# A change to a kernel

A Trainium2 kernel in raw Bass. Each change is traced through the code before it is run; then its result is given, and at the end why.

## The inputs

From the reference program:

~~~python
D_MODEL = 1024
BATCH = 1
SEQ = 256
DEPTH = 1
N_META = 16
BLOCK_Q = 128
EPS = 1e-6
MLA_HEADS = 8
MLA_Q_RANK = 256
MLA_KV_RANK = 256
MLA_NOPE_DIM = 64
MLA_ROPE_DIM = 32
MLA_V_DIM = 64
MLA_QK_DIM = MLA_NOPE_DIM + MLA_ROPE_DIM
ROPE_THETA = 10000.0
DIFF_HEADS = 4
DIFF_HEAD_DIM = 64
DIFF_V_DIM = 2 * DIFF_HEAD_DIM
DIFF_QK_WIDTH = DIFF_HEADS * 2 * DIFF_HEAD_DIM
DIFF_V_WIDTH = DIFF_HEADS * DIFF_V_DIM
NUM_BUCKETS = 32
MAX_DISTANCE = 128
_S1 = MLA_Q_RANK
_S2 = _S1 + MLA_KV_RANK
_S3 = _S2 + MLA_ROPE_DIM
_S4 = _S3 + DIFF_QK_WIDTH
_S5 = _S4 + DIFF_QK_WIDTH
IN_WIDTH = _S5 + DIFF_V_WIDTH
IN_SPLITS = (_S1, _S2, _S3, _S4, _S5)
MIX_WIDTH = MLA_HEADS * MLA_V_DIM + DIFF_V_WIDTH
PEER_HEADS = 8
PEER_N_KEYS = 128
PEER_N_EXPERTS = PEER_N_KEYS * PEER_N_KEYS
PEER_TOPK = 16
PEER_QUERY_DIM = 256
PEER_SUBKEY_DIM = PEER_QUERY_DIM // 2
PEER_CHUNK = 128
MEM_LEN = 256
HEAD_DIM = 64
CONV_CH = D_MODEL // 4
MOBA_WIDTH = D_MODEL // 2
GLA_WIDTH = D_MODEL // 4
def setup_inputs(seed=0):
    out = dict(first_inputs(seed))
    for name, value in second_inputs(seed + 1).items():
        if name != "x":
            out[name + "_2"] = value
    return out
def setup_inputs(seed=0):
    import zlib
    import numpy as np
    out = dict(_drawn_inputs(seed))
    spreads = {}
    factors = {'mla_q_norm': 5.27,
     'mla_kv_norm': 4.521,
     'mla_qk_norm_q': 5.222,
     'mla_qk_norm_k': 5.171,
     'sc_conv_b_2': 6.914,
     'gla_b_gate_2': 8.0,
     'gla_norm_g_2': 4.787,
     'norm_xattn_g_2': 8.0,
     'norm_mem_g_2': 8.0,
     'ffn_conv_b_2': 27.752,
     'norm_ffn_g_2': 8.0}
    for name, (base, spread) in spreads.items():
        noise = np.random.default_rng([zlib.crc32(name.encode()), seed]).standard_normal(out[name].shape)
        drawn = base * np.exp(spread * noise) if base else spread * noise
        out[name] = __import__('jax').numpy.asarray(drawn.astype(out[name].dtype))
    for name, factor in factors.items():
        out[name] = (out[name] * factor).astype(out[name].dtype)
    return out
~~~

## The kernel

This version passes the check below. Parts that the changes do not touch are left out, as marked.

~~~python
from contextlib import ExitStack
import math
import numpy as np
import concourse.bass as bass
from concourse import mybir
F32 = mybir.dt.float32
F32R = mybir.dt.float32r
BF16 = mybir.dt.bfloat16
U32 = mybir.dt.uint32
ALU = mybir.AluOpType
ACT = mybir.ActivationFunctionType
AX = mybir.AxisListType
P = 128
D = 1024
KT = D // P
NQ = 256
N_META = 16
# ... lines 18 to 20 left out
RING = 4
LOADS_AHEAD = RING + 2
QK, NOPE, ROPE, HEADS = 96, 64, 32, 8
DH = 4
# ... lines 25 to 27 left out
LINE = FAR + NQ + 1
PH, NKEYS, TOPK = 8, 128, 16
# ... lines 30 to 32 left out
MH, GH, GDK, GDV, CHUNK = 8, 4, 32, 64, 64
# ... lines 34 to 41 left out
B_EARLY = B_QUERY + 4 * PH
B_BESIDE = B_QUERY + 2 * PH + EARLY - EARLY_G
B_V = B_QUERY + 2 * PH + EARLY
# ... lines 45 to 57 stand in the diff
                  ("xattn", 8), ("mem", 8), ("ffn2", 8), ("cw", 6 * FT), ("cb", 2 * FT), ("final", 8)):
    PARAMS[_name] = (sum(n for _, n in PARAMS.values()), _n)
# ... lines 60 to 80 left out
class At:
    def __init__(self, first, i=0, stride=0):
        self.first, self.i, self.stride = first, i, stride
    def plus(self, k):
        return At(self.first + k, self.i, self.stride)
    def mod(self, m):
        assert self.stride % m == 0
        return self.first % m
    def div(self, m):
        assert self.stride % m == 0
        return self.value(self.first // m, self.stride // m)
    def value(self, first=None, stride=None):
        first = self.first if first is None else first
        stride = self.stride if stride is None else stride
        return first + self.i * stride if stride else first
def build(nc, dram):
    ctx = ExitStack()
    with ctx:
# ... lines 99 to 101 left out
        def sem(name):
            if name not in sems:
                sems[name] = ctx.enter_context(nc.semaphore(name))
            return sems[name]
# ... lines 106 to 108 left out
        x_op = sb("x_op", [P, 2, KT * NK], F32R)
# ... lines 110 to 120 left out
        with nc.sbuf_tensor("before_first", [P, 22272], F32):
            with nc.sbuf_tensor("first_op", [P, 2, KT, NQ], F32R) as first_op:
# ... lines 123 to 127 left out
        ps = ctx.enter_context(nc.psum_tensor("ps", [P, 8, 512], F32))
# ... lines 129 to 138 left out
        sq = area(KT * NK)
        xf = area(KT * NK)
# ... lines 141 to 145 left out
        probs_t = area(2, 2 * NQ)
# ... lines 147 to 197 left out
        o_diff = proj.rearrange("p a b -> p (a b)")[:, 0:DH * NQ].rearrange("p (a b) -> p a b", a=DH)
# ... lines 199 to 212 left out
        soft = area(2, PH, TOPK)
# ... lines 214 to 219 left out
        proj2 = area(25, NQ)
        conv_u = area(2, NQ)
        conv_y = area(2, NQ)
# ... lines 223 to 239 left out
        y_gla = area(2, NQ)
# ... lines 241 to 260 left out
        def pcol(name, k=0, rows=P):
            return par[0:rows, PARAMS[name][0] + k:PARAMS[name][0] + k + 1]
        def con(name, rows=P, at=None):
# ... lines 264 to 269 left out
        def x_k(part, k, T):
            return x_op[:, part, k * T:(k + 1) * T]
        def x_all(part, T):
            return x_op[:, part, 0:KT * T]
        def flat2(a):
            return a.rearrange("p a b -> p (a b)")
        def banks(a, n):
            return ps[:, a:a + n, :].rearrange("p a b -> p (a b)")
# ... lines 278 to 286 left out
        M_IN2 = M_PEER
        M_OUT2 = M_IN2 + 25
        M_XQ = M_OUT2 + KT
        M_XO = M_XQ + 2
        M_FFN = M_XO + 2
        R_ATTN, R_MEM, R_PEER, R_MIX, R_XATTN, R_FFN, R_FINAL = range(7)
# ... lines 293 to 314 left out
        U_MLA, U_DIFF, U_MOBA, U_X = (0, HEADS, HEADS + 2 * DH, HEADS + 2 * DH + MH)
# ... lines 316 to 323 left out
        def out_tile(kind, h):
            return h // 2 + dict(mla=0, moba=2, xattn=KT - 2)[kind]
# ... lines 326 to 338 left out
            return sum(NQ - first for _, _, first, _ in key_tiles(u))
        def memory_at(j):
# ... lines 341 to 348 stand in the diff
        BEGUN_BANK = (2, 3, 6)
        def out_bank_of(k):
            return BEGUN_BANK[k] if k < BEGUN_OUT else (M_OUT + k) % 2
        def walk(a, b):
            for i in range(a, b + 2):
                yield (i if i < b else None, i - 1 if a <= i - 1 < b else None, i - 2 if i - 2 >= a else None)
# ... lines 355 to 361 left out
        def _(sp):
# ... lines 363 to 368 left out
                    sp.wait_ge(sem("block_used"), n.first - RING + 1)
# ... lines 370 to 378 left out
                    sp.wait_ge(sem("bank_free"), m.value())
# ... lines 380 to 388 left out
            for n in range(RING, B_EARLY + LOADS_AHEAD):
# ... lines 390 to 399 left out
                if RING + 8 <= n < RING + 8 + DH:
                    h = n - RING - 8
                    sp.wait_ge(sem("line_stored"), 32)
                    for t in range(2):
                        start = FAR - N_META - P * t
                        src = skewed[h, start:start + P * (LINE - 1)].rearrange("(p j) -> p j", j=LINE - 1)[:, 0:NK]
# ... lines 406 to 449 left out
        def _(pool):
# ... lines 451 to 456 left out
            def los(a, b):
                for n in range(a, b):
                    if lo_owner(n) == "pool":
                        lo(At(n))
# ... lines 461 to 476 left out
            def normalise(a, b):
                for u in range(a, b):
                    x = units[u]
                    if x["kind"] == "diff" and x["map"] == 1:
                        continue
                    pool.wait_ge(sem("row_inverse"), u + 1)
                    for t in range(2):
                        s = scores_sb[:, u % 3, t, 0:seen(u, t)]
                        ins = pool.tensor_tensor(s, s, row_inv[:, u % 3, t:t + 1].to_broadcast([P, seen(u, t)]), ALU.mult)
                    ins.then_inc(sem("probs_normed"), 1)
# ... lines 487 to 504 left out
            pool.wait_ge(sem("block_used"), UNDIVIDED_IN)
# ... lines 506 to 530 left out
            def even(first, end):
                first += first % 2
                rounds = (end - first) // RING
                with pool.Fori(0, rounds) as i:
                    for j in range(0, RING, 2):
# ... lines 536 to 543 stand in the diff
            pool.wait_ge(sem("x_odd"), KT // 2 * operands(R_XATTN))
            los(B_XO, B_FFN)
            normalise(U_X, U_END)
            los(B_FFN, B_FFN + 2)
            for b in range(2):
                pool.wait_ge(sem("rms_squares"), KT * R_FFN + 4 * b + 4)
                pool.tensor_tensor(sq[:, 4 * b * NQ:(4 * b + 2) * NQ], sq[:, 4 * b * NQ:(4 * b + 2) * NQ],
                                   sq[:, (4 * b + 2) * NQ:(4 * b + 4) * NQ], ALU.add).then_inc(sem("squares_folded"), 1)
            even(B_FFN + 2, N_BLOCKS)
        @block.scalar
        def _(act):
# ... lines 555 to 558 left out
                    act.wait_ge(sem("block_used"), n.plus(1 - RING).value())
                act.activation(w_hi[:, s, :], raw[:, s, :], ACT.Copy).then_inc(sem("hi_done"), 1)
            ahead = [0]
            def his(upto):
                while ahead[0] < min(upto, N_BLOCKS):
                    if lo_owner(ahead[0]):
                        hi(At(ahead[0]))
                    ahead[0] += 1
            def evacuate(n, m, dst, rows=P, T=NQ, scale=1.0):
                act.wait_ge(sem("block_used"), n + 1)
                act.activation(dst, ps[0:rows, m % 2, 0:T], ACT.Copy, scale=scale).then_inc(sem("bank_free"), 1)
# ... lines 570 to 575 left out
                act.activation(rt[:, 0:T], ps[:, bank, 0:T], ACT.Sqrt, scale=1.0 / D, bias=E_MODEL).then_inc(sem("rms_root"), 1)
            def norm_hi(r, T, n, tiles=range(KT)):
                if n:
                    act.wait_ge(sem("block_used"), n)
# ... lines 580 to 582 left out
            def gained_hi(r, gain, tiles):
                for k in tiles:
                    act.activation(x_k(0, k, NQ), res[:, k, :], ACT.Copy, scale=pcol(gain, k)).then_inc(sem("rms_hi"), 1)
# ... lines 586 to 609 left out
                act.wait_ge(sem("block_used"), B_IN + j + 1)
# ... lines 611 to 623 left out
                ins.then_inc(sem("bank_free"), 1)
            def lat_squares(w):
                src, n = ((proj[:, 0:2, N_META:NK], NQ), (proj[:, 2:4, :], NK))[w]
                act.wait_ge(sem("bank_free"), M_IN + 2 * w + 2)
# ... lines 628 to 646 left out
            act.wait_ge(sem("rms_root"), R_ATTN + 1)
# ... lines 648 to 660 left out
            squares(flat2(mem_t[:, :, :]), 0, NQ, KT)
            evacuate_in(5)
            act.wait_ge(sem("q_product"), 1)
# ... lines 664 to 673 stand in the diff
            evacuate_in(8)
            v_out(2)
# ... lines 676 to 680 left out
            act.activation(rk[0:8, 0, :], ps[0:8, 3, 0:NK], ACT.Sqrt, scale=1.0 / QK, bias=E_MODEL[0:8]).then_inc(sem("k_root"), 1)
# ... lines 682 to 698 left out
                    act.wait_ge(sem("block_used"), B_MEM + j + 1)
# ... lines 700 to 707 left out
            def soft(u):
                act.wait_ge(sem("max_ready"), u + 1)
                kind, h = units[u]["kind"], units[u]["head"]
                for t in range(2):
                    n = seen(u, t)
                    s = scores_sb[:, u % 3, t, 0:n]
                    src = ps[:, 2 + 2 * (u % 2) + t, 0:n] if kind == "xattn" else s
                    ins = act.activation(s, src, ACT.Exp, scale=rq[:, 0, t, h:h + 1] if kind == "mla" else 1.0,
                                         bias=row_max[:, u % 3, t:t + 1], accum_out=row_sum[:, u % 3, t:t + 1])
                ins.then_inc(sem("exp_done"), 1)
            def probs_out(u):
                o = units[u]["out"]
                act.wait_ge(sem("probs_turned"), o + 1)
                n = probs_width(u)
                act.activation(probs_t[:, o % 2, 0:n], ps[:, 6, 0:n], ACT.Copy).then_inc(sem("probs_ready"), 1)
            def head_out(u):
# ... lines 724 to 740 stand in the diff
                        soft(s)
                    if o is not None and units[o]["out"] is not None:
                        head_out(o)
                    if p is not None and units[p]["out"] is not None:
                        probs_out(p)
                    if s == U_MOBA - 1:
                        act.activation(eps[:, 5:6], eps[:, 4:5], ACT.Sqrt)
                    if s in MEMORY_AT:
# ... lines 749 to 756 stand in the diff
            act.wait_ge(sem("sub_sum"), 1)
            act.activation(sub_r, ps[0:8, 0, 0:NQ], ACT.Sqrt, scale=1.0 / (P * (1 - LAMBDA_INIT) ** 2),
                           bias=E_SUB[0:8]).then_inc(sem("sub_root"), 1)
            memory_out(3)
            for h in range(DH):
                act.wait_ge(sem("sub_ready"), h + 1)
                act.activation(x_k(0, 4 + h, NQ), xf[:, h * NQ:(h + 1) * NQ], ACT.Copy).then_inc(sem("sub_hi"), 1)
# ... lines 764 to 766 left out
                act.wait_ge(sem("bank_free"), M_OUT + j + 1)
# ... lines 768 to 778 left out
            act.wait_ge(sem("inverse"), 1)
# ... lines 780 to 790 left out
                act.wait_ge(sem("bank_free"), M_QUERY + 2 * c + 2)
                act.activation(a_out[:, c, :], ge[:, c, :], ACT.Gelu).then_inc(sem("undivided_gelu"), 1)
            def early(c, m):
                act.wait_ge(sem("block_used"), m.plus(B_QUERY - M_QUERY + 1).value())
                if c.first >= RING:
                    act.wait_ge(sem(f"early_stored{c.mod(RING)}"), c.div(RING) * 16)
                act.activation(a_out[:, c.mod(RING), :], ps[:, m.mod(2), 0:NQ], ACT.Gelu).then_inc(sem("bank_free"), 1)
            act.wait_ge(sem("bank_free"), M_QUERY + UNDIVIDED)
# ... lines 799 to 808 left out
                    act.wait_ge(sem("soft_in"), 1)
# ... lines 810 to 827 left out
                act.wait_ge(sem("block_used"), d.value(B_PEER + max(2 * d.first, 1), 2 * d.stride))
# ... lines 829 to 843 left out
            act.wait_ge(sem("block_used"), B_IN2 - 3)
# ... lines 845 to 857 left out
            act.wait_ge(sem("block_used"), B_IN2 - 2)
# ... lines 859 to 877 left out
            for n in range(NCH):
                last = csum[:, CHUNK * n + CHUNK - 1:CHUNK * n + CHUNK]
# ... lines 880 to 884 left out
            act.wait_ge(sem("bank_free"), M_IN2 + 7)
            act.activation(flat2(silu_o), flat2(proj2[:, 22:24, :]), ACT.Silu).then_inc(sem("silu_ready"), 1)
            act.wait_ge(sem("gla_turned"), 1)
            act.activation(flat2(v_gla), banks(2, 2)[0:CHUNK, :], ACT.Copy).then_inc(sem("gla_v"), 1)
            act.activation(flat2(kend_t), ps[0:CHUNK, 4, :], ACT.Copy).then_inc(sem("gla_v"), 1)
            his(B_IN2 + 12)
            act.wait_ge(sem("gla_out"), 1)
            act.activation(sq[:, 0:2 * NQ].rearrange("p (a b) -> p a b", a=2), ps[:, 2:4, 0:NQ], ACT.Square
                           ).then_inc(sem("gla_squares"), 1)
            act.activation(o_gla, ps[:, 2:4, 0:NQ], ACT.Copy).then_inc(sem("gla_o"), 1)
# ... lines 895 to 914 stand in the diff
            attention(U_X, U_END, 1)
            his(B_FFN + 2)
            sqrt_table()
            for b in range(2):
                act.wait_ge(sem("bank_free"), M_XO + b + 1)
# ... lines 920 to 927 left out
                    act.wait_ge(sem("bank_free"), p.value(M_FFN + 2 * p.first + half + 1, 2 * p.stride))
# ... lines 929 to 955 left out
            act.wait_ge(sem("bank_free"), M_FFN + 2 * (FT - 1) + 1)
# ... lines 957 to 973 left out
        def _(dve):
            steps = [0]
            def step(ins):
                steps[0] += 1
                ins.then_inc(sem("dve_step"), 1)
                dve.wait_ge(sem("dve_step"), steps[0])
# ... lines 980 to 985 left out
            def los(upto):
                while ahead[0] < min(upto, N_BLOCKS):
                    if lo_owner(ahead[0]) == "dve":
                        lo(At(ahead[0]))
                    ahead[0] += 1
# ... lines 991 to 1002 left out
            def gained_lo(r, gain, tiles=range(KT)):
                for k in tiles:
                    dve.wait_ge(sem("rms_hi"), KT * (operands(r) - 1) + k + 1)
                    dve.scalar_tensor_tensor(out=x_k(1, k, NQ), in0=res[:, k, :], scalar=pcol(gain, k), in1=x_k(0, k, NQ).bitcast(F32),
                                             op0=ALU.mult, op1=ALU.subtract).then_inc(sem("x_odd" if k % 2 else "x_even"), 1)
            def inverse_root(r, T=NQ):
                dve.wait_ge(sem("rms_root"), r + 1)
# ... lines 1010 to 1053 left out
            dve.wait_ge(sem("rms_root"), R_MEM + 1)
# ... lines 1055 to 1060 left out
            dve.wait_ge(sem("bank_free"), M_IN + 5)
# ... lines 1062 to 1105 left out
            def soft_in(u):
# ... lines 1107 to 1109 left out
                src = [ps[:, b + t, 0:seen(u, t)] for t in range(2)]
# ... lines 1111 to 1125 left out
                if x["kind"] == "diff":
                    if u == U_DIFF:
                        dve.wait_ge(sem("bias_ready"), 1)
                    for t in range(2):
                        ins = dve.scalar_tensor_tensor(out=s[t], in0=src[t], scalar=rq[:, 1, t, 2 * h + x["map"]:2 * h + x["map"] + 1],
                                                       in1=bias[:, h, t, 0:seen(u, t)], op0=ALU.mult, op1=ALU.add)
                elif x["kind"] == "moba":
                    rel = con("rel", at=cst2).rearrange("p (t k) -> p t k", t=2)
                    for t in range(2):
                        ins = dve.scalar_tensor_tensor(out=s[t], in0=rel[:, t, 0:seen(u, t)], scalar=2.0 ** (-8.0 * (h + 1) / MH),
# ... lines 1136 to 1145 left out
            def inverse(u):
                x, r = units[u], row_inv[:, u % 3, :]
                dve.wait_ge(sem("exp_done"), u + 1)
                ins = dve.reciprocal(r, row_sum[:, u % 3, :])
                if x["kind"] == "diff" and x["map"] == 1:
                    step(ins)
                    ins = dve.tensor_scalar(r, r, lam[:, 7:8], None, ALU.mult)
                ins.then_inc(sem("row_inverse"), 1)
            def combine(u):
                dve.wait_ge(sem("row_inverse"), u + 1)
                dve.wait_ge(sem("probs_normed"), u)
                for t in range(2):
                    n = seen(u, t)
                    s = scores_sb[:, u % 3, t, 0:n]
                    ins = dve.scalar_tensor_tensor(out=s, in0=s, scalar=row_inv[:, u % 3, t:t + 1], in1=scores_sb[:, (u - 1) % 3, t, 0:n],
                                                   op0=ALU.mult, op1=ALU.add)
                ins.then_inc(sem("probs_normed"), 1)
            def finish(u):
                x, o = units[u], units[u]["out"]
                if o is None or x["kind"] == "diff":
                    return
# ... lines 1167 to 1179 stand in the diff
                    if s is not None and s >= a + begun:
                        soft_in(s)
                    if before is not None:
                        finish(before)
                    if p is not None and p >= a + inverted:
                        inverse(p)
                        if units[p]["kind"] == "diff" and units[p]["map"] == 1:
                            combine(p)
# ... lines 1188 to 1197 stand in the diff
            soft_in(U_MLA)
            for t in range(3):
# ... lines 1200 to 1212 left out
                                  ).then_inc(sem("y_ready"), 1)
            dve.wait_ge(sem("y_hi"), HEADS + DH)
# ... lines 1215 to 1226 left out
                dve.wait_ge(sem("block_used"), n + 1)
                dve.tensor_tensor(dst, ps[:, bank, 0:NQ], src, ALU.add).then_inc(sem("bank_free"), 1)
# ... lines 1229 to 1236 left out
            def undivided(w):
                dst = q_peer[:, w // 2, :] if w % 2 == 0 else ge[:, w // 2, :]
                dve.wait_ge(sem("block_used"), B_QUERY + w + 1)
                dve.tensor_tensor(dst, ps[:, (M_QUERY + w) % 2, 0:NQ], rb[:, 0:NQ], ALU.mult).then_inc(sem("bank_free"), 1)
# ... lines 1241 to 1244 left out
            dve.wait_ge(sem("rms_root"), R_PEER + 1)
            dve.reciprocal(rb[:, 0:NQ], rt[:, 0:NQ]).then_inc(sem("inverse"), 1)
            dve.wait_ge(sem("inverse"), 1)
# ... lines 1248 to 1289 left out
                              ).then_inc(sem("soft_in"), 1)
# ... lines 1291 to 1348 left out
                    dve.wait_ge(sem("block_used"), c.value(n, c.stride if c.first < EARLY else 2 * c.stride))
# ... lines 1350 to 1367 left out
                dve.wait_ge(sem("bank_free"), M_PEER - RING + 1 + c)
# ... lines 1369 to 1384 left out
            dve.wait_ge(sem("block_used"), B_IN2 - 3)
# ... lines 1386 to 1393 left out
                        dve.wait_ge(sem("block_used"), (B_IN2, N_BLOCKS)[r])
# ... lines 1395 to 1402 left out
            def evacuate_in2(j):
                while at_in2[0] <= j:
                    k = at_in2[0]
                    los(B_IN2 + k + 3)
                    tile = IN2_ORDER[k]
                    dve.wait_ge(sem("block_used"), B_IN2 + k + 1)
                    dve.scalar_tensor_tensor(out=proj2[:, tile, :], in0=ps[:, (M_IN2 + k) % 2, 0:NQ],
                                             scalar=0.125 if 6 <= tile < 10 else 1.0, in1=rb[:, 0:NQ], op0=ALU.mult, op1=ALU.mult
                                             ).then_inc(sem("bank_free"), 1)
                    at_in2[0] += 1
# ... lines 1413 to 1424 left out
            dve.wait_ge(sem("bank_free"), M_IN2 + 3)
# ... lines 1426 to 1437 left out
            for n in range(NCH - 1):
                dve.wait_ge(sem("gla_update"), n + 1)
                step(dve.tensor_tensor(upd[:, n, :], ps[:, 2 + n % 2, 0:256], con("gblk", at=cst2), ALU.mult))
                ins = dve.scalar_tensor_tensor(out=state[:, n + 1, :], in0=state[:, n, :], scalar=decay[:, n:n + 1],
# ... lines 1442 to 1452 left out
            for t in range(2):
                step(dve.reciprocal(acc_sb[:, NQ * t:NQ * (t + 1)], acc_sb[:, NQ * t:NQ * (t + 1)]))
                evacuate_in2(13 + t)
            dve.wait_ge(sem("gla_o"), 1)
            step(dve.scalar_tensor_tensor(out=flat2(y_gla), in0=flat2(o_gla), scalar=pcol("gla"), in1=acc_sb[:, 0:512],
# ... lines 1458 to 1488 stand in the diff
                dve.wait_ge(sem("block_used"), B_XQ + j + 1)
                dve.scalar_tensor_tensor(out=q_x[:, j, :], in0=ps[:, (M_XQ + j) % 2, 0:NQ], scalar=0.125, in1=rb[:, 0:NQ],
                                         op0=ALU.mult, op1=ALU.mult).then_inc(sem("bank_free"), 1)
# ... lines 1492 to 1494 left out
            for b in range(2):
                dve.wait_ge(sem("block_used"), B_XO + b + 1)
                four = flat2(res[:, 4 * b:4 * b + 4, :])
                dve.tensor_tensor(four, banks(2 + 2 * b, 2), four, ALU.add).then_inc(sem("bank_free"), 1)
                los(B_FFN + 1)
                dve.wait_ge(sem("bank_free"), M_XO + b + 1)
# ... lines 1501 to 1505 left out
                dve.wait_ge(sem("block_used"), p.value(done, 3 * p.stride))
                dve.tensor_tensor(up_out[:, half, p.mod(2), :], ps[:, half, 0:NQ], rb[:, 0:NQ], ALU.mult
                                  ).then_inc(sem("bank_free"), 1)
# ... lines 1509 to 1528 left out
                    dve.wait_ge(sem("block_used"), used)
# ... lines 1530 to 1562 left out
            dve.wait_ge(sem("block_used"), N_BLOCKS - 3)
            dve.tensor_tensor(up_out[:, 1, 1, :], ps[:, 0, 0:NQ], rb[:, 0:NQ], ALU.mult).then_inc(sem("bank_free"), 1)
            dve.wait_ge(sem("tap_done"), 2 * (FT - 1) + 1)
            for back, done in ((1, "conv_step"), (2, "conv_done")):
                dve.scalar_tensor_tensor(out=conv_g[:, 1, back:NQ], in0=up_out[:, 1, 1, 0:NQ - back],
                                         scalar=pcol("cw", 6 * (FT - 1) + 5 - back), in1=conv_g[:, 1, back:NQ],
                                         op0=ALU.mult, op1=ALU.add).then_inc(sem(done), 1)
# ... lines 1570 to 1576 left out
        def _(pe):
            def parts(s, wa, wb, k_hi, k_lo):
# ... lines 1579 to 1586 stand in the diff
                for k in tiles:
# ... lines 1588 to 1594 stand in the diff
                return (sem("bank_free"), m - 1) if m >= 2 else None
            def projections(n, m, count, T=NQ, ready=None):
                for j in range(count):
                    project(At(n + j), (m + j) % 2, T, bank_free(m + j), ready if j == 0 else None)
# ... lines 1599 to 1603 left out
            def norm(r, T, bank=2):
                for k in range(KT):
# ... lines 1606 to 1614 stand in the diff
                pe.wait_ge(sem("rms_squares"), KT * (r + 1))
                pe.matmul(ps[:, 2, 0:NQ], ones[:, :], sq[:, (KT - 1) * NQ:KT * NQ], start=False, stop=True
                          ).then_inc(sem("rms_sum"), 1)
# ... lines 1618 to 1648 left out
                mm.then_inc(sem("block_used"), 1)
# ... lines 1650 to 1700 left out
            pe.wait_ge(sem("in_squares"), 5)
            for k in range(2):
# ... lines 1703 to 1711 stand in the diff
            values(2)
            project_in(9)
            pe.wait_ge(sem("q_squares"), 1)
# ... lines 1715 to 1741 left out
            pe.wait_ge(sem("bank_free"), M_IN + 13)
# ... lines 1743 to 1772 left out
                        mm.then_inc(sem("block_used"), 1)
# ... lines 1774 to 1780 left out
            def scores(u):
                x = units[u]
                h, b = x["head"], 2 + 2 * (u % 2)
                if u >= 2:
                    pe.wait_ge(sem("exp_done" if units[u - 2]["kind"] == "xattn" else "scores_read"), u - 1)
                for t in range(2):
                    c, n = slice(P * t, P * t + P), seen(u, t)
                    half = slice(64 * (h % 2), 64 * (h % 2) + 64)
                    if x["kind"] == "mla":
                        q, k = q_full[:, h, c], k_full[:, h, 0:n]
                    elif x["kind"] == "diff":
# ... lines 1792 to 1805 stand in the diff
                    return
                pe.wait_ge(sem("probs_normed"), u + 1)
# ... lines 1808 to 1814 left out
            def weigh(u):
# ... lines 1816 to 1823 left out
                for t, key, first, at in key_tiles(u):
                    if x["kind"] == "mla":
                        v = v_mla[:, t, pair]
                    elif x["kind"] == "diff":
                        v = v_diff[:, t, P * h:P * h + P]
                    elif x["kind"] == "moba":
# ... lines 1830 to 1836 stand in the diff
                pe.wait_ge(sem("sub_squares"), h + 1)
                mm = pe.matmul(ps[0:8, 0, 0:NQ], pair_in[:, 6 - 2 * h:14 - 2 * h], sq[:, h * NQ:(h + 1) * NQ],
# ... lines 1839 to 1841 left out
            def out_begun(j, tiles):
                if j == 2 and tiles[0] == 0:
                    pe.wait_ge(sem("probs_ready"), HEADS + DH)
                project(At(B_OUT + j), out_bank_of(j), NQ, None, None, tiles)
            def attention(a, b, begun, fill=None):
# ... lines 1847 to 1854 stand in the diff
                        out_begun(0, range(3, 4))
                        out_begun(1, range(0, 2))
                    if o is not None:
                        weigh(o)
                        if units[o]["kind"] == "diff" and units[o]["out"] is not None and units[o]["head"]:
                            sub_sum(units[o]["head"] - 1)
                    if b == U_MOBA and p in LAST_MEMORY[1]:
                        memory(3, LAST_MEMORY[1][p])
                    if b == U_MOBA and p == b - 1:
                        pe.wait_ge(sem("scores_read"), b)
                        pe.wait_ge(sem("y_ready"), HEADS)
                        out_begun(0, range(0, 3))
                    if p in ENTRY_WARM:
                        keep_warm(ENTRY_WARM[p], 0)
                    if p is not None:
                        turn(p)
                    if s in MEMORY_AT:
                        memory(MEMORY_AT.index(s))
            scores(U_MLA)
            pe.wait_ge(sem("bank_free"), M_OUT)
# ... lines 1875 to 1895 left out
                        (lambda k: (sem("y_ready"), HEADS // 2 + k + 1)) if j == 0 else None, range(KT // 2, KT))
# ... lines 1897 to 1899 left out
                project(At(B_OUT + j), out_bank_of(j), NQ, (sem("bank_free"), M_OUT + j - 1))
# ... lines 1901 to 1910 left out
                pe.wait_ge(sem("bank_free"), M_QUERY + 2 * j + 1)
# ... lines 1912 to 1924 left out
            last = B_BESIDE - B_EARLY - 1
# ... lines 1926 to 1946 left out
                    project(At(B_BESIDE + j, i, RING), m.mod(2), NQ, (sem("bank_free"), m.plus(-1).value()))
# ... lines 1948 to 1959 left out
                mm.then_inc(sem("block_used"), 1)
# ... lines 1961 to 1968 left out
                mm.then_inc(sem("block_used"), 1)
# ... lines 1970 to 1997 left out
            pe.wait_ge(sem("bank_free"), M_PEER)
# ... lines 1999 to 2009 left out
            def project_in2(j, count=1):
                projections(B_IN2 + j, M_IN2 + j, count, NQ, operand(R_MIX) if j == 0 else None)
# ... lines 2012 to 2063 left out
            spread(4, con("blk64", at=cst2), sq, 2 * NQ).then_inc(sem("gla_sum"), 1)
            project_in2(11)
            pe.wait_ge(sem("bank_free"), M_IN2 + 11)
            for t in range(2):
# ... lines 2068 to 2091 stand in the diff
            pe.wait_ge(sem("kv_back"), 16)
            scores(U_X)
            scores(U_X + 1)
            project(At(B_XQ + 1), (M_XQ + 1) % 2, NQ, None, None, range(KT // 2, KT))
            pe.wait_ge(sem("bank_free"), M_XO)
            def cross_out(b, k, tiles=range(4)):
# ... lines 2098 to 2100 left out
                for f in tiles:
                    a = (2 * f + k) * P
                    for j, (w, x) in enumerate(parts(n.mod(RING), a, a + P, x_k(0, KT - 2 + k, NQ), x_k(1, KT - 2 + k, NQ))):
                        mm = pe.matmul(ps[:, 2 + 2 * b + f // 2, (f % 2) * NQ:(f % 2 + 1) * NQ], w, x,
# ... lines 2105 to 2111 stand in the diff
            cross_out(1, 0)
            pe.wait_ge(sem("y_ready"), HEADS + DH + MH + XH)
# ... lines 2114 to 2116 left out
            def up(p, n):
                for half in range(2):
                    free = (sem("bank_free"), p.value(M_FFN + 2 * p.first - 1 + half, 2 * p.stride)) if p.first else None
# ... lines 2120 to 2287 left out
~~~

## The check

Each version is built for the chip and then run in the instruction-level simulator with its race detector on. The run must end, and the outputs must be finite and agree with the reference within bounds. A version can fail by a data race, a semaphore race, a deadlock, NaN or inf, wrong values, a read of memory that it has not written, or a refusal by the build. The simulator fills memory that was never written with NaN and refuses most reads of bytes that still belong to an earlier tile.

## Change 1, to the kernel above

~~~diff
--- before.py
+++ after.py
@@ -45,13 +45,14 @@
 B_PEER = B_V + EARLY
 B_IN2 = B_PEER + 2 * (NKEYS - EARLY)
 B_OUT2 = B_IN2 + 25
+B_FILL = B_OUT2 - 8
 B_XQ = B_OUT2 + KT
 B_XO = B_XQ + 2
 B_FFN = B_XO + 2
 N_BLOCKS = B_FFN + 3 * FT - 1
 HALF = FF - P * (FT - 1)
 assert HALF == P // 2 and FT % 4 == 2
-IN2_ORDER = [24, 18, 19, 20, 21, 22, 23, 14, 15, 16, 17, 0, 1, 2, 3, 4, 5, 6, 10, 7, 11, 8, 12, 9, 13]
+IN2_ORDER = [24, 18, 19, 20, 21, 22, 23, 14, 15, 16, 17, 6, 10, 7, 11, 2, 8, 12, 3, 9, 13, 4, 5, 0, 1]
 PARAMS = {}
 for _name, _n in (("attn", 8), ("qn", 2), ("kvn", 2), ("qkq", 1), ("qkk", 1), ("tail", 1), ("qkp", 2), ("dq", 1), ("dk", 1), ("lam", 4),
                   ("subln", 1), ("ffn", 8), ("mix", 8), ("scw", 6), ("scb", 2), ("gate_b", 1), ("gla", 1),
@@ -341,8 +342,12 @@
             return ps[:, 0, NQ:2 * NQ] if j == 3 else ps[:, 0, 0:NQ]
         def sub_rows(h):
             return ps[:, 4 + h // 2, (h % 2) * NQ:(h % 2 + 1) * NQ]
-        def out_bank(o):
-            return 7 if o % 2 == 0 else 1
+        def out_at(o, rows=slice(0, P), first=0):
+            if 0 <= o - HEADS - DH < MH:
+                return ps[rows, 7, (o % 2) * NQ + first:(o % 2 + 1) * NQ]
+            return ps[rows, 7 if o % 2 == 0 else 1, first:NQ]
+        def y_k(kind, part, k):
+            return first_op[:, part, k, :] if kind == "moba" else x_k(part, k, NQ)
         def outputs_read(o):
             return min(o - 1, HEADS) if o <= HEADS + DH else o - 1
         BEGUN_OUT = 3
@@ -536,8 +541,10 @@
                         lo(At(first + j, i, RING))
                 los(first + RING * rounds, end)
             even(B_V + 2, B_IN2 + 2)
-            even(B_IN2 + 2, B_OUT2 + 2)
-            normalise(U_MOBA, U_X)
+            even(B_IN2 + 2, B_FILL + 2)
+            for i in range(MH):
+                los(B_FILL + 2 + i, B_FILL + 3 + i)
+                normalise(U_MOBA + i, U_MOBA + i + 1)
             pool_at[0] = B_OUT2 + 2
             add_squares(R_XATTN, B_OUT2)
             los(pool_at[0], B_XO)
@@ -664,10 +671,10 @@
             act.wait_ge(sem("heads_zero"), 1)
             act.activation(flat2(q_mla), banks(4, 4)[0:QK, :], ACT.Copy, scale=pcol("qkq", rows=QK))
             act.activation(flat2(rope_p), banks(4, 4)[QK:P, :], ACT.Copy).then_inc(sem("q_raw"), 1)
-            act.activation(xf[0:QK, 0:HEADS * NQ], banks(4, 4)[0:QK, :], ACT.Square).then_inc(sem("q_squares"), 1)
             act.wait_ge(sem("rms_sum"), R_MEM + 1)
             act.activation(mem_rt, ps[:, 3, 0:NQ], ACT.Sqrt, scale=1.0 / D, bias=E_MODEL).then_inc(sem("rms_root"), 1)
             evacuate_in(6)
+            act.activation(xf[0:QK, 0:HEADS * NQ], banks(4, 4)[0:QK, :], ACT.Square).then_inc(sem("q_squares"), 1)
             evacuate_in(7)
             v_out(0)
             v_out(1)
@@ -724,17 +731,15 @@
                 kind, h, o = units[u]["kind"], units[u]["head"], units[u]["out"]
                 act.wait_ge(sem("out_done"), o + 1)
                 if kind == "diff":
-                    act.activation(sq[:, h * NQ:(h + 1) * NQ], ps[:, out_bank(o), 0:NQ], ACT.Square).then_inc(sem("sub_squares"), 1)
-                    dst, src = o_diff[:, h, :], ps[:, out_bank(o), 0:NQ]
+                    act.activation(sq[:, h * NQ:(h + 1) * NQ], out_at(o), ACT.Square).then_inc(sem("sub_squares"), 1)
+                    dst, src = o_diff[:, h, :], out_at(o)
                 else:
                     rows = slice(64 * (h % 2), 64 * (h % 2) + 64)
-                    dst, src = x_k(0, out_tile(kind, h), NQ)[rows], ps[rows, out_bank(o), 0:NQ]
+                    dst, src = y_k(kind, 0, out_tile(kind, h))[rows], out_at(o, rows)
                 act.activation(dst, src, ACT.Copy).then_inc(sem("y_hi"), 1)
-            def mix_hi():
-                act.wait_ge(sem("block_used"), B_OUT2)
-                act.wait_ge(sem("mix_ready"), 2)
-                act.activation(x_op[:, 0, 0:2 * NQ], flat2(conv_y), ACT.Copy).then_inc(sem("mix_hi"), 1)
-                act.activation(x_op[:, 0, 6 * NQ:8 * NQ], flat2(y_gla), ACT.Copy).then_inc(sem("mix_hi"), 1)
+            def mix_hi(w, src, a):
+                act.wait_ge(sem("mix_ready"), w + 1)
+                act.activation(first_op[:, 0, a:a + 2, :], src, ACT.Copy).then_inc(sem("mix_hi"), 1)
             def attention(a, b, begun=0):
                 for s, p, o in walk(a, b):
                     if s is not None and s >= a + begun:
@@ -749,8 +754,6 @@
                         memory_out(MEMORY_AT.index(s))
                     if s in OUT_HI_AT:
                         his(B_OUT + OUT_HI_AT[s])
-                    if s == U_MOBA + 3:
-                        mix_hi()
                     if s in CROSS_HI_AT:
                         his(B_XO + CROSS_HI_AT[s])
             attention(U_MLA, U_MOBA)
@@ -895,20 +898,28 @@
             his(B_IN2 + 13)
             act.wait_ge(sem("gla_sum"), 1)
             act.activation(acc_sb[:, 0:512], ps[:, 4, :], ACT.Sqrt, scale=1.0 / GDV, bias=E_MODEL).then_inc(sem("gla_root"), 1)
-            his(B_IN2 + 25)
-            his(B_IN2 + 26)
+            his(B_FILL + 2)
             soft(U_MOBA)
             soft(U_MOBA + 1)
-            his(B_IN2 + 27)
-            attention(U_MOBA, U_X, 2)
+            for i, (s, p, o) in enumerate(walk(U_MOBA, U_X)):
+                if s is not None and i >= 2:
+                    soft(s)
+                his(min(B_FILL + 4 + i, B_OUT2 + RING))
+                if i == 3:
+                    mix_hi(0, y_gla, 6)
+                if i == 9:
+                    mix_hi(1, conv_y, 0)
+                if o is not None:
+                    head_out(o)
+                if p is not None:
+                    probs_out(p)
             for j in range(KT):
                 his(B_OUT2 + j + (3 if j < KT - 1 else 4))
                 if j == KT // 2:
                     sqrt_table()
                 act.wait_ge(sem("bank_free"), M_OUT2 + j + 1)
+                gained_hi(R_XATTN, "xattn", (j,))
                 squares(res[:, j, :], j, NQ)
-            act.wait_ge(sem("block_used"), B_XQ)
-            gained_hi(R_XATTN, "xattn", range(KT))
             root(R_XATTN, NQ)
             act.activation(eps[:, 5:6], eps[:, 4:5], ACT.Exp)
             soft(U_X)
@@ -1167,13 +1178,12 @@
                 rows = slice(64 * (x["head"] % 2), 64 * (x["head"] % 2) + 64)
                 k = out_tile(x["kind"], x["head"])
                 dve.wait_ge(sem("y_hi"), o + 1)
-                dve.tensor_tensor(x_k(1, k, NQ)[rows], ps[rows, out_bank(o), 0:NQ], x_k(0, k, NQ)[rows].bitcast(F32),
+                dve.tensor_tensor(y_k(x["kind"], 1, k)[rows], out_at(o, rows), y_k(x["kind"], 0, k)[rows].bitcast(F32),
                                   ALU.subtract).then_inc(sem("y_ready"), 1)
-            def mix_lower():
-                for w, (src, a) in enumerate(((conv_y, 0), (y_gla, 6))):
-                    dve.wait_ge(sem("mix_hi"), w + 1)
-                    dve.tensor_tensor(x_op[:, 1, a * NQ:(a + 2) * NQ], flat2(src), x_op[:, 0, a * NQ:(a + 2) * NQ].bitcast(F32),
-                                      ALU.subtract).then_inc(sem("mix_lo"), 1)
+            def mix_lower(w, src, a):
+                dve.wait_ge(sem("mix_hi"), w + 1)
+                dve.tensor_tensor(first_op[:, 1, a:a + 2, :], src, first_op[:, 0, a:a + 2, :].bitcast(F32),
+                                  ALU.subtract).then_inc(sem("mix_lo"), 1)
             def attention(a, b, begun=0, inverted=0):
                 before = None
                 for s, p, o in walk(a, b):
@@ -1188,10 +1198,6 @@
                     before = o
                     if s == OUT_LO_AT:
                         los(B_OUT + 1)
-                    if s == U_MOBA + 2:
-                        los(B_OUT2 + 2)
-                    if s == U_MOBA + 4:
-                        mix_lower()
                     if s == U_X + 2:
                         los(B_XO + 2)
                 finish(before)
@@ -1458,31 +1464,44 @@
                                           op0=ALU.mult, op1=ALU.mult))
             dve.wait_ge(sem("silu_ready"), 1)
             dve.tensor_tensor(flat2(y_gla), flat2(y_gla), flat2(silu_o), ALU.mult).then_inc(sem("mix_ready"), 1)
-            evacuate_in2(16)
-            dve.wait_ge(sem("bank_free"), M_IN2 + 17)
-            step(dve.tensor_tensor(flat2(conv_u), flat2(proj2[:, 2:4, :]), flat2(proj2[:, 4:6, :]), ALU.mult))
-            for t in range(2):
-                w = [pcol("scw", 3 * t + j) for j in range(3)]
-                step(dve.tensor_scalar(conv_y[:, t, :], conv_u[:, t, :], w[2], pcol("scb", t), ALU.mult, ALU.add))
-                for back in (1, 2):
-                    step(dve.scalar_tensor_tensor(out=conv_y[:, t, back:NQ], in0=conv_u[:, t, 0:NQ - back], scalar=w[2 - back],
-                                                  in1=conv_y[:, t, back:NQ], op0=ALU.mult, op1=ALU.add))
-                evacuate_in2(17 + t)
-            dve.tensor_tensor(flat2(conv_y), flat2(conv_y), flat2(proj2[:, 0:2, :]), ALU.mult).then_inc(sem("mix_ready"), 1)
-            evacuate_in2(21)
             soft_in(U_MOBA)
-            evacuate_in2(22)
+            evacuate_in2(15)
             soft_in(U_MOBA + 1)
             inverse(U_MOBA)
-            evacuate_in2(23)
+            evacuate_in2(16)
             inverse(U_MOBA + 1)
-            evacuate_in2(24)
-            attention(U_MOBA, U_X, 2, 2)
+            for i, (s, p, o) in enumerate(walk(U_MOBA, U_X)):
+                if i >= 3:
+                    finish(U_MOBA + i - 3)
+                if p is not None and i >= 3:
+                    inverse(p)
+                if s is not None and i >= 2:
+                    soft_in(s)
+                if 1 <= i <= 8:
+                    evacuate_in2(16 + i)
+                if i == 5:
+                    mix_lower(0, y_gla, 6)
+                if i == 6:
+                    dve.wait_ge(sem("bank_free"), M_IN2 + 23)
+                    step(dve.tensor_tensor(flat2(conv_u), flat2(proj2[:, 2:4, :]), flat2(proj2[:, 4:6, :]), ALU.mult))
+                if i in (6, 7):
+                    t = i - 6
+                    w = [pcol("scw", 3 * t + j) for j in range(3)]
+                    step(dve.tensor_scalar(conv_y[:, t, :], conv_u[:, t, :], w[2], pcol("scb", t), ALU.mult, ALU.add))
+                    for back in (1, 2):
+                        step(dve.scalar_tensor_tensor(out=conv_y[:, t, back:NQ], in0=conv_u[:, t, 0:NQ - back], scalar=w[2 - back],
+                                                      in1=conv_y[:, t, back:NQ], op0=ALU.mult, op1=ALU.add))
+                if i == 8:
+                    dve.wait_ge(sem("bank_free"), M_IN2 + 25)
+                    dve.tensor_tensor(flat2(conv_y), flat2(conv_y), flat2(proj2[:, 0:2, :]), ALU.mult).then_inc(sem("mix_ready"), 1)
+            mix_lower(1, conv_y, 0)
+            finish(U_X - 1)
             for k in range(KT):
                 los(B_OUT2 + k + 3)
                 add_residual(B_OUT2 + k, (M_OUT2 + k) % 2, res[:, k, :], res[:, k, :])
-            dve.wait_ge(sem("bank_free"), M_XQ)
-            gained_lo(R_XATTN, "xattn")
+                if k:
+                    gained_lo(R_XATTN, "xattn", (k - 1,))
+            gained_lo(R_XATTN, "xattn", (KT - 1,))
             los(B_XQ + 2)
             inverse_root(R_XATTN)
             for j in range(2):
@@ -1579,8 +1598,8 @@
                 return ((w_hi[:, s, wa:wb], k_hi), (w_hi[:, s, wa:wb], k_lo), (w_lo[:, s, wa:wb], k_hi))
             def arrived(n):
                 pe.wait_ge(*rest_taken(n))
-            def project(n, m_bank, T=NQ, free=None, ready=None, tiles=range(KT), last=KT - 1, x=x_k):
-                if 0 in tiles:
+            def project(n, m_bank, T=NQ, free=None, ready=None, tiles=range(KT), last=KT - 1, x=x_k, first=0):
+                if first in tiles:
                     arrived(n)
                     if free is not None:
                         pe.wait_ge(*free)
@@ -1588,7 +1607,7 @@
                     if ready is not None and ready(k) is not None:
                         pe.wait_ge(*ready(k))
                     for j, (w, xp) in enumerate(parts(n.mod(RING), k * P, k * P + P, x(0, k, T), x(1, k, T))):
-                        mm = pe.matmul(ps[:, m_bank, 0:T], w, xp, start=(k == 0 and j == 0), stop=(k == last and j == 2))
+                        mm = pe.matmul(ps[:, m_bank, 0:T], w, xp, start=(k == first and j == 0), stop=(k == last and j == 2))
                 if last in tiles:
                     mm.then_inc(sem("block_used"), 1)
             def bank_free(m):
@@ -1606,9 +1625,6 @@
                     norm_sum(r, k, T, bank)
             def operand(r):
                 return lambda k: (sem("x_odd" if k % 2 else "x_even"), KT // 2 * (operands(r) - 1) + k // 2 + 1)
-            def mixed(n, m, r, begun):
-                projections(n + begun, m + begun, KT - begun)
-                mixed_sum(r)
             def mixed_sum(r):
                 pe.wait_ge(sem("squares_added"), KT - 2 if r == R_PEER else 2 * (KT - 2))
                 pe.matmul(ps[:, 2, 0:NQ], ones[:, :], sq[:, 0:NQ], start=True, stop=False)
@@ -1703,9 +1719,9 @@
                 mm = pe.matmul(ps[:, 3, 0:NQ], ones[:, :], sq[:, k * NQ:(k + 1) * NQ], start=(k == 0), stop=(k == 1))
             mm.then_inc(sem("rms_sum"), 1)
             project_in(6)
-            pe.wait_ge(sem("rms_root"), R_MEM + 1)
             pe.wait_ge(sem("lat_ready"), 2)
             values(0)
+            pe.wait_ge(sem("rms_root"), R_MEM + 1)
             values(1)
             project_in(7)
             project_in(8)
@@ -1792,14 +1808,17 @@
                         half = slice(64 * x["map"], 64 * x["map"] + 64)
                         q, k = dqn[half, h, c], dkn[half, h, 0:n]
                     elif x["kind"] == "moba":
+                        if t == 0 and h % 2 == 0:
+                            pe.wait_ge(sem("bank_free"), M_IN2 + (13, 15, 18, 21)[h // 2])
                         q, k = proj2[half, 6 + h // 2, c], proj2[half, 10 + h // 2, 0:n]
                     else:
                         q, k = q_x[half, h // 2, c], kv_x[half, h // 2, 0:n]
                     mm = pe.matmul(ps[:, b + t, 0:n], q, k, start=True, stop=True)
                 mm.then_inc(sem("scores_done"), 1)
             def outputs_out(o):
-                pe.wait_ge(sem("y_hi"), o - 1)
-                pe.wait_ge(sem("y_ready"), outputs_read(o))
+                one = 0 < o - HEADS - DH <= MH
+                pe.wait_ge(sem("y_hi"), o - 1 + one)
+                pe.wait_ge(sem("y_ready"), outputs_read(o) + one)
             def turn(u):
                 o = units[u]["out"]
                 if o is None:
@@ -1830,7 +1849,7 @@
                         v = v_moba[:, t, pair]
                     else:
                         v = kv_x[:, 2 + t, pair]
-                    mm = pe.matmul(ps[:, out_bank(o), first:NQ], v, probs_t[:, o % 2, at:at + NQ - first],
+                    mm = pe.matmul(out_at(o, first=first), v, probs_t[:, o % 2, at:at + NQ - first],
                                    start=(t == 0), stop=(key + P == x["keys"]), skip_group_check=True)
                 mm.then_inc(sem("out_done"), 1)
             def sub_sum(h):
@@ -1847,8 +1866,8 @@
                 for s, p, o in walk(a, b):
                     if s is not None and a + begun <= s + 1 < b:
                         scores(s + 1)
-                    if s is None and fill is not None:
-                        fill(0 if p is not None else 1)
+                    if fill is not None:
+                        fill(s, p)
                     if b == U_MOBA and o in LAST_MEMORY[0]:
                         memory(3, LAST_MEMORY[0][o])
                     if b == U_MOBA and o == b - 1:
@@ -2068,24 +2087,39 @@
                 for f in range(4):
                     mm = pe.transpose(ps[:, 6 + t, f * P:f * P + P], proj2[:, 14 + f, P * t:P * t + P], ident)
                 mm.then_inc(sem("mv_turned"), 1)
-            project_in2(12, 10)
+            project_in2(12, 3)
             pe.wait_ge(sem("gla_o"), 1)
             pe.wait_ge(sem("gla_root"), 1)
-            pe.wait_ge(sem("bank_free"), M_IN2 + 19)
             scores(U_MOBA)
-            project_in2(22)
+            project_in2(15)
             scores(U_MOBA + 1)
-            project_in2(23, 2)
-            pe.wait_ge(sem("bank_free"), M_OUT2)
+            project_in2(16)
             pe.wait_ge(sem("mv_ready"), 2)
-            def first_out2(part):
-                pe.wait_ge(sem("mix_lo"), part + 1)
-                project(At(B_OUT2), M_OUT2 % 2, tiles=(range(0, 2), range(6, 8))[part], last=None)
-            assert M_OUT2 % 2 == 0
-            attention(U_MOBA, U_X, 2, first_out2)
-            pe.wait_ge(sem("y_ready"), HEADS + DH + MH)
-            project(At(B_OUT2), M_OUT2 % 2, tiles=range(2, 6), last=5)
-            mixed(B_OUT2, M_OUT2, R_XATTN, 1)
+            def mixed_k(part, k, T):
+                return first_op[:, part, k, :]
+            def moba_done(heads):
+                pe.wait_ge(sem("y_ready"), HEADS + DH + heads)
+            def first_out2(tiles):
+                project(At(B_OUT2), M_OUT2 % 2, NQ, bank_free(M_OUT2), None, tiles, last=5, x=mixed_k, first=6)
+            def fill_moba(s, p):
+                if s is not None:
+                    project_in2(17 + s - U_MOBA)
+                elif p is not None:
+                    pe.wait_ge(sem("mix_lo"), 1)
+                    first_out2((6, 7))
+                    moba_done(4)
+                    first_out2((2, 3))
+                else:
+                    moba_done(6)
+                    first_out2((4,))
+            attention(U_MOBA, U_X, 2, fill_moba)
+            pe.wait_ge(sem("mix_lo"), 2)
+            first_out2((0, 1))
+            moba_done(MH)
+            first_out2((5,))
+            for j in range(1, KT):
+                project(At(B_OUT2 + j), (M_OUT2 + j) % 2, NQ, bank_free(M_OUT2 + j), x=mixed_k)
+            mixed_sum(R_XATTN)
             projections(B_XQ, M_XQ, 1, NQ, operand(R_XATTN))
             project(At(B_XQ + 1), (M_XQ + 1) % 2, NQ, bank_free(M_XQ + 1), None, range(KT // 2))
             pe.wait_ge(sem("bank_free"), M_XQ + 1)
@@ -2105,7 +2139,10 @@
                                        start=(k == 0 and j == 0 and f % 2 == 0), stop=(k == 1 and j == 2), skip_group_check=True)
                 if k == 1:
                     mm.then_inc(sem("block_used"), 1)
-            def first_heads(part):
+            def first_heads(s, p):
+                if s is not None:
+                    return
+                part = 0 if p is not None else 1
                 pe.wait_ge(sem("y_ready"), HEADS + DH + MH + 2)
                 cross_out(0, 0, range(2 * part, 2 * part + 2))
             attention(U_X, U_END, 2, first_heads)
~~~

### Trace

1. Hunks in order.
 - Constants: `B_FILL = B_OUT2 - 8` (= B_IN2+17) and a new IN2_ORDER tail.
 - `out_at`: MoBA heads go to halves of PSUM bank 7. `y_k`: MoBA heads go into `first_op`.
 - Pool: `lo` blocks interleaved with `normalise`.
 - ACT, early: the `q_squares` Square moves after `evacuate_in(6)`.
 - ACT, later: `head_out`, `mix_hi(w, src, a)`, an unrolled MoBA loop, and `gained_hi` per tile without the `block_used` B_XQ wait.
 - DVE: `finish`, `mix_lower`, the unrolled loop with evacuations 17..24 and the conv, and `gained_lo` per tile without the `bank_free` M_XQ wait.
 - PE: `project` gains `first`, `mixed` goes, the `rms_root` wait moves past `values(0)`, `scores` waits per head pair, `outputs_out` is raised by `one`, and `fill(s, p)` and `mixed_k` are new.

2. IN2_ORDER. Positions 0..10 are unchanged. Position 11 holds tile 6, 12:10, 13:7, 14:11, 15:2, 16:8, 17:12, 18:3, 19:9, 20:13, 21:4, 22:5, 23:0, 24:1, a full permutation. MoBA pairs need counts 13, 15, 18, 21, and the code has `(13, 15, 18, 21)[h // 2]`. The conv reads tiles 2..5, last at position 22, and waits M_IN2+23. The final product reads tiles 0 and 1 and waits M_IN2+25. All agree. The loader that consumes the order is left out.

3. Bank 7 halves. Does a `start` for an odd head destroy the even head, or collide with its readers? The Trainium skill says that a first matmul clears written-bits over the whole 2 KiB bank and that two engines must not touch one bank and quadrant together. For o=13, `one` is true, so PE waits y_hi >= 13 and y_ready >= 13, meaning head o=12 has been copied by ACT and subtracted by DVE. o=19 waits 19. o=20 (first cross head, bank 7) also has `one` true and waits 20. o=12 itself waits y_hi >= 11 and y_ready >= 8; bank 7 was last used by the transposes, and PE waits `mv_ready` 2 first. Data survives a bit clear anyway, and the earlier half has been read. No collision remains.

4. Do these stricter waits deadlock? Number the loop trips i=0..9 and MoBA units 16..23.
 - PE trip i: scores(17+i) from i=1, projection 17+i, weigh(14+i), turn(15+i).
 - DVE trip i: finish(13+i), inverse(15+i), soft_in(16+i), evacuation 16+i.
 - ACT trip i: soft(16+i), hi(B_IN2+20+i), head_out(14+i), probs_out(15+i).
 First trip: projection 17 needs bank_free M_IN2+16, which is evacuation 15, issued after soft_in(16); its scores precede it on PE.
 Trip 3: weigh(17) needs finish(16), first on DVE trip 3; that needs head_out(16) on ACT trip 2, after weigh(16) on PE trip 2. DVE trip 2 needs scores(18) and projection 18 from PE trip 1. turn(18) needs inverse(18) on DVE trip 3.
 Every dependence goes to an earlier trip, or to an earlier item of the same trip, so no cycle forms.

5. Last trips. Trip 8 on PE: mix_lo 1 comes from DVE trip 5, fed by ACT trip 3. moba_done(4) asks y_ready 16, finish(19), DVE trip 6. Trip 9: moba_done(6) asks finish(21), DVE trip 8. weigh(23) asks finish(22), DVE trip 9. ACT trip 9 `mix_hi(1, …)` asks mix_ready 2, given on DVE trip 8, whose evacuation 24 uses projection 24 from PE trip 7. Afterwards mix_lo 2 and finish(23) follow. All waits are met.

6. Weight ring. ACT before the loop: hi(B_IN2+18) needs block 14 used, and PE issues it before its `gla_o` and `gla_root` waits. ACT trip 0 needs block 16, which PE does before its loop. ACT trip i needs projection 16+i, PE trip i-1. ACT trip 8 reaches B_OUT2+3 and needs block_used B_OUT2, satisfied by projection 24. Pool trip i takes block B_FILL+2+i only where Pool owns it (its hi is done at ACT trip i-1, or at trip 0 for the first), then normalises 16+i for PE trip i+1. DVE reaches block B_IN2+18+i at trip i, ready for PE trip i+1. The last block in the range Pool's loop scans is B_FILL+9 = B_OUT2+1, matching `pool_at[0] = B_OUT2 + 2`.

7. Split OUT2 group. Order is 6,7 | 2,3 | 4 | 0,1 | 5. `start` is at k=6, j=0 and `stop` plus `block_used` at k=5, so each tile is used once. The bank wait is M_OUT2-1 = M_IN2+24, evacuation 23, the same parity bank. Tiles 2,3 are heads 0..3, tile 4 heads 4,5, tile 5 heads 6,7; the counts agree.

8. Early scores. Is PSUM of the GLA phase still in use? Banks 2,3 are covered by `gla_o`, bank 4 by `gla_root`. Bank 5 users sit in omitted lines; nothing printed reads it after `gla_out`. Scores 18 to 23 wait `scores_read`.

9. Removed waits on `x_op`. OUT2 now reads `first_op`, so the last earlier readers of `x_op` are the IN2 projections. ACT writes tile j after bank_free M_OUT2+j+1, and DVE lo follows rms_hi; both lie past projection 24. Tile k-1 is lowered after residual k, so DVE never waits on an ACT step that needs a later DVE step. The shapes `first_op[:, 1, a:a + 2, :]` and `y_gla` are both 128 x 2 x 256, and the F32R writes are bitcast for reading as before.

10. Early reorder. The old `rms_root` wait also implied the q Square had finished reading banks 4..7. Could `values(0)` now hit those banks? Its destination is left out. The moved wait protects `mem_rt` reading bank 3 before values(1), which suggests banks other than 4..7. PE still waits `q_squares` later. ACT needs only projection 6 before the Square, so nothing cycles.

11. `first_op` memory. It is allocated in a nested scope at 22272 floats and later areas overlap it. Which areas occupy those 16 KiB during MoBA is left out, so it is undecided; no printed line shows a live buffer there. The old name `out_bank` is gone from every printed use, and `mixed` likewise.

12. Weighing. No certain fault appears. The riskiest access is the late write into `first_op`, whose neighbours are unseen. The riskiest visible one is the shared bank 7, closed by `pe.wait_ge(sem("y_ready"), outputs_read(o) + one)`. The forecast is a pass, with a data race or overwritten values through the `first_op` overlap as the chief alternative.

Verdict before the run: it passes the check (chance of passing: 66 in 100).

### Result

The version passed the check. It also gave the right result on a Trainium2 chip.

## Why change 1 passed

A near version failed with a data race:

~~~text
PsumBankConflict: PSUM bank conflict (core 0): PE WRITE(ps) and the earlier DVE READ(ps) both use PSUM bank 7, partitions 0-31, and nothing orders them: the earlier instruction is DVE instruction #1205 and engine PE is only synchronized with DVE instructions through #1197.
Prior Instruction I-3860 : DVE TensorTensor wait:S[y_hi]>=13 out=[dt.float32r@first_op_set+2560:[[4096, 64], [1, 256]]] in=[dt.float32@ps_set+3584:[[4096, 64], [1, 256]], dt.float32@first_op_set+512:[[4096, 64], [1, 256]]] op=AluOpType.subtract  update:S[y_ready]++1
[cut]
~~~

From that version to this one:

~~~diff
--- before.py
+++ after.py
@@ -1472,8 +1472,10 @@
             inverse(U_MOBA + 1)
             for i, (s, p, o) in enumerate(walk(U_MOBA, U_X)):
+                if i >= 3:
+                    finish(U_MOBA + i - 3)
+                if p is not None and i >= 3:
+                    inverse(p)
                 if s is not None and i >= 2:
                     soft_in(s)
-                if p is not None and i >= 3:
-                    inverse(p)
                 if 1 <= i <= 8:
                     evacuate_in2(16 + i)
@@ -1493,6 +1495,4 @@
                     dve.wait_ge(sem("bank_free"), M_IN2 + 25)
                     dve.tensor_tensor(flat2(conv_y), flat2(conv_y), flat2(proj2[:, 0:2, :]), ALU.mult).then_inc(sem("mix_ready"), 1)
-                if i >= 3:
-                    finish(U_MOBA + i - 3)
             mix_lower(1, conv_y, 0)
             finish(U_X - 1)
@@ -1817,6 +1817,7 @@
                 mm.then_inc(sem("scores_done"), 1)
             def outputs_out(o):
-                pe.wait_ge(sem("y_hi"), o - 1)
-                pe.wait_ge(sem("y_ready"), outputs_read(o))
+                one = 0 < o - HEADS - DH <= MH
+                pe.wait_ge(sem("y_hi"), o - 1 + one)
+                pe.wait_ge(sem("y_ready"), outputs_read(o) + one)
             def turn(u):
                 o = units[u]["out"]
~~~

The likeliest break is `out_at`. It puts even and odd MoBA heads in the two halves of PSUM bank 7, so writing one head touches the bank from which the previous head may still be being read. Disjoint columns do not help: the Trainium skill's rule is per bank and 32-partition quadrant.

The near version waited `pe.wait_ge(sem("y_ready"), outputs_read(o))`. For o=13 that is y_ready 12, which does not cover head o=12's own subtraction. The message names that subtraction: it waits `y_hi` >= 13, reads `ps_set+3584` (7 × 512, the even half of bank 7) and writes `first_op_set+2560` (part 1, tile 2). The PE instruction is cut from the message; it is likely the next head's `pe.matmul(out_at(o, first=first), ...)`.

With `one = 0 < o - HEADS - DH <= MH` and `outputs_read(o) + one`, o=13 waits y_hi 13 and y_ready 13, o=19 waits 19, and o=20, the first cross head, waits 20. ACT's copy and DVE's subtraction have then finished with the bank. The old kernel alternated banks 7 and 1, so waiting one head further back was enough.

The stricter wait closes no cycle: weigh(17), on PE trip 3, needs finish(16), which opens DVE trip 3. The stricter wait with `finish` left last in the trip was not run.

The trace in hindsight. The forecast was right. Step 3 decided it, reaching the bank-7 hazard and the line that closes it, with counts 13, 19 and 20 that recount correctly; steps 4 and 5 showed that the stricter waits still get met. Step 2 left the loader of `IN2_ORDER` unseen, step 8 the users of bank 5, step 10 the destination of `values(0)`, and step 11 the areas overlapping `first_op`. The pass with the race detector settles those doubts for the simulator. The correct result on the chip shows no harm in that run.

To carry over. When successive results move from alternating PSUM banks into halves of one bank, check that the writer waits for every reader of the immediately preceding result, one count later than before. Then check that the later wait is met by work that does not depend on that writer.
